# Kernel tail reworked: folding of the gathered-row sums, residual add, final norm and output store shared over TensorE, VectorE, ScalarE and GpSimd

A Trainium2 kernel in raw Bass, reviewed for correctness before it was run.

## The reference

~~~python
import jax, jax.numpy as jnp
from jax import lax
import numpy as np
D_MODEL = 1024
BATCH = 1
SEQ = 256
DEPTH = 1
GRID_W = 64
CTX_LEN = 256
EPS = 1e-6
GROUP_DIM = 64
CONV_GROUPS = 4
CONV_W = CONV_GROUPS * GROUP_DIM
CONV_K = 3
SGU_GROUPS = 4
SGU_W = SGU_GROUPS * GROUP_DIM
CHUNK = 128
NA_HEADS = 8
NA_HEAD_DIM = GROUP_DIM
NA_W = NA_HEADS * NA_HEAD_DIM
NA_KH = 8
NA_KW = 16
MIX_W = CONV_W + SGU_W + NA_W
IN_W = 3 * CONV_W + 2 * SGU_W + 3 * NA_W
PEER_HEADS = 8
PEER_NKEYS = 128
PEER_N = PEER_NKEYS * PEER_NKEYS
PEER_DKEY = 256
PEER_TOPK = 16
TOKEN_BLOCK = 128
kernel_name = "hybrid_conv_sgu_natten_peer_dit"
def rmsnorm(x, g):
    xf = x.astype(jnp.float32)
    y = xf * lax.rsqrt(jnp.mean(xf * xf, axis=-1, keepdims=True) + EPS)
    return (y * g.astype(jnp.float32)).astype(x.dtype)
def group_rmsnorm(y, g, groups):
    shp = y.shape
    y = rmsnorm(y.reshape(*shp[:-1], groups, shp[-1] // groups), g.reshape(groups, -1))
    return y.reshape(shp)
def split_proj(p):
    a = p[..., :3 * CONV_W]
    s = p[..., 3 * CONV_W:3 * CONV_W + 2 * SGU_W]
    qkv = p[..., 3 * CONV_W + 2 * SGU_W:]
    return a, s, qkv
def to_heads(qkv):
    b, t, _ = qkv.shape
    q, k, v = jnp.split(qkv, 3, axis=-1)
    return (q.reshape(b, t, NA_HEADS, NA_HEAD_DIM), k.reshape(b, t, NA_HEADS, NA_HEAD_DIM),
            v.reshape(b, t, NA_HEADS, NA_HEAD_DIM))
def short_conv_mixer(p, w):
    gate_b, gate_c, xin = jnp.split(p, 3, axis=-1)
    z = jnp.pad(gate_c * xin, ((0, 0), (1, 1), (0, 0)))
    conv = z[:, :-2] * w[0] + z[:, 1:-1] * w[1] + z[:, 2:] * w[2]
    return gate_b * conv
def spatial_gating_mixer(p, w_s, b_s, g_v):
    b, t, _ = p.shape
    u, v = jnp.split(jax.nn.gelu(p), 2, axis=-1)
    v = group_rmsnorm(v, g_v, SGU_GROUPS)
    v = v.reshape(b, t // CHUNK, CHUNK, SGU_GROUPS, GROUP_DIM)
    mixed = jnp.einsum('gpq,bnqgc->bnpgc', w_s, v) + b_s.T[None, None, :, :, None]
    return u * mixed.reshape(b, t, SGU_W)
def neighbourhood_attention(q, k, v, kc, vc, rpb):
    b, t, h, dh = q.shape
    rows = t // GRID_W
    kh = min(NA_KH, rows)
    scale = dh ** -0.5
    qg = q.reshape(b, rows, GRID_W, h, dh)
    kg = k.reshape(b, rows, GRID_W, h, dh)
    vg = v.reshape(b, rows, GRID_W, h, dh)
    cols = jnp.arange(GRID_W)
    col_start = jnp.clip(cols - NA_KW // 2, 0, GRID_W - NA_KW)
    col_idx = col_start[:, None] + jnp.arange(NA_KW)[None, :]
    rpb_c = rpb[:, :, col_idx - cols[:, None] + (NA_KW - 1)]
    def row_step(r):
        rs = jnp.clip(r - kh // 2, 0, rows - kh)
        q_r = lax.dynamic_index_in_dim(qg, r, axis=1, keepdims=False)
        k_n = lax.dynamic_slice_in_dim(kg, rs, kh, axis=1)[:, :, col_idx]
        v_n = lax.dynamic_slice_in_dim(vg, rs, kh, axis=1)[:, :, col_idx]
        bias = rpb_c[:, rs + jnp.arange(kh) - r + (NA_KH - 1)]
        s_loc = jnp.einsum('bqhd,biqjhd->bhqij', q_r, k_n) * scale
        s_loc = s_loc + jnp.transpose(bias, (0, 2, 1, 3))[None]
        s_ctx = jnp.einsum('bqhd,bkhd->bhqk', q_r, kc) * scale
        s = jnp.concatenate([s_loc.reshape(b, h, GRID_W, kh * NA_KW), s_ctx], axis=-1)
        pr = jax.nn.softmax(s.astype(jnp.float32), axis=-1).astype(v.dtype)
        p_loc = pr[..., :kh * NA_KW].reshape(b, h, GRID_W, kh, NA_KW)
        p_ctx = pr[..., kh * NA_KW:]
        return (jnp.einsum('bhqij,biqjhd->bqhd', p_loc, v_n)
                + jnp.einsum('bhqk,bkhd->bqhd', p_ctx, vc))
    out = lax.map(row_step, jnp.arange(rows))
    return jnp.transpose(out, (1, 0, 2, 3, 4)).reshape(b, t, h * dh)
def context_attention(qc, kc, vc):
    s = jnp.einsum('bqhd,bkhd->bhqk', qc, kc) * (NA_HEAD_DIM ** -0.5)
    pr = jax.nn.softmax(s.astype(jnp.float32), axis=-1).astype(vc.dtype)
    return jnp.einsum('bhqk,bkhd->bqhd', pr, vc).reshape(qc.shape[0], qc.shape[1], NA_W)
def merge_heads(y_conv, y_sgu, y_na, out_norm_g, w_out):
    y = jnp.concatenate([y_conv, y_sgu, y_na], axis=-1)
    return group_rmsnorm(y, out_norm_g, MIX_W // GROUP_DIM) @ w_out
def peer_ffn(h, w_q, sub_keys, u_tab, v_tab):
    n, d = h.shape
    blocks = h.reshape(n // TOKEN_BLOCK, TOKEN_BLOCK, d)
    def block_step(hb):
        q = (hb @ w_q).reshape(TOKEN_BLOCK, PEER_HEADS, 2, PEER_DKEY // 2)
        s = jnp.einsum('thpd,hpkd->thpk', q, sub_keys).astype(jnp.float32)
        top_s, top_i = lax.top_k(s, PEER_TOPK)
        cand_s = (top_s[:, :, 0, :, None] + top_s[:, :, 1, None, :]).reshape(TOKEN_BLOCK, PEER_HEADS, -1)
        cand_i = (top_i[:, :, 0, :, None] * PEER_NKEYS + top_i[:, :, 1, None, :]).reshape(TOKEN_BLOCK, PEER_HEADS, -1)
        best_s, best_pos = lax.top_k(cand_s, PEER_TOPK)
        expert = jnp.take_along_axis(cand_i, best_pos, axis=-1)
        g = jax.nn.softmax(best_s, axis=-1)
        act = jax.nn.gelu(jnp.einsum('thkd,td->thk', u_tab[expert], hb))
        wgt = g.astype(act.dtype) * act
        return jnp.einsum('thk,thkd->td', wgt, v_tab[expert])
    return lax.map(block_step, blocks).reshape(n, d)
def setup_inputs(seed: int = 0) -> dict:
    key = jax.random.key(seed)
    ks = jax.random.split(key, 21)
    D = D_MODEL
    def nrm(k, shape, s):
        return jax.random.normal(k, shape, jnp.float32) * s
    return {
        "x": nrm(ks[0], (BATCH, SEQ, D), 1.0),
        "c": nrm(ks[1], (BATCH, D), 1.0),
        "ctx": nrm(ks[2], (BATCH, CTX_LEN, D), 1.0),
        "c_ctx": nrm(ks[3], (D,), 1.0),
        "ada_w": nrm(ks[4], (DEPTH, D, 6 * D), 0.5 * D ** -0.5),
        "ada_b": nrm(ks[5], (DEPTH, 6 * D), 0.02),
        "norm1_g": 1.0 + nrm(ks[6], (DEPTH, D), 0.05),
        "w_in": nrm(ks[7], (DEPTH, D, IN_W), D ** -0.5),
        "conv_w": nrm(ks[8], (DEPTH, CONV_K, CONV_W), CONV_K ** -0.5),
        "sgu_w": nrm(ks[9], (DEPTH, SGU_GROUPS, CHUNK, CHUNK), CHUNK ** -0.5),
        "sgu_b": 1.0 + nrm(ks[10], (DEPTH, SGU_GROUPS, CHUNK), 0.1),
        "sgu_norm_g": 1.0 + nrm(ks[11], (DEPTH, SGU_W), 0.05),
        "na_rpb": nrm(ks[12], (DEPTH, NA_HEADS, 2 * NA_KH - 1, 2 * NA_KW - 1), 0.2),
        "out_norm_g": 1.0 + nrm(ks[13], (DEPTH, MIX_W), 0.05),
        "w_out": nrm(ks[14], (DEPTH, MIX_W, D), MIX_W ** -0.5),
        "norm2_g": 1.0 + nrm(ks[15], (DEPTH, D), 0.05),
        "peer_wq": nrm(ks[16], (DEPTH, D, PEER_HEADS * PEER_DKEY), D ** -0.5),
        "peer_subkeys": nrm(ks[17], (DEPTH, PEER_HEADS, 2, PEER_NKEYS, PEER_DKEY // 2), (PEER_DKEY // 2) ** -0.5),
        "peer_u": nrm(ks[18], (DEPTH, PEER_N, D), D ** -0.5),
        "peer_v": nrm(ks[19], (DEPTH, PEER_N, D), 0.5),
        "final_norm_g": 1.0 + nrm(ks[20], (D,), 0.05),
    }
def reference(x, c, ctx, c_ctx, ada_w, ada_b, norm1_g, w_in, conv_w, sgu_w, sgu_b, sgu_norm_g,
              na_rpb, out_norm_g, w_out, norm2_g, peer_wq, peer_subkeys, peer_u, peer_v,
              final_norm_g):
    b, t, d = x.shape
    xc = ctx
    for l in range(DEPTH):
        last = l == DEPTH - 1
        sh1, sc1, g1, sh2, sc2, g2 = jnp.split((jax.nn.silu(c) @ ada_w[l] + ada_b[l])[:, None, :], 6, axis=-1)
        csh1, csc1, cg1, csh2, csc2, cg2 = jnp.split(jax.nn.silu(c_ctx) @ ada_w[l] + ada_b[l], 6, axis=-1)
        h = rmsnorm(x, norm1_g[l]) * (1.0 + sc1) + sh1
        hc = rmsnorm(xc, norm1_g[l]) * (1.0 + csc1) + csh1
        a_l, s_l, qkv_l = split_proj(h @ w_in[l])
        a_c, s_c, qkv_c = split_proj(hc @ w_in[l])
        q, k, v = to_heads(qkv_l)
        qc, kc, vc = to_heads(qkv_c)
        y = merge_heads(short_conv_mixer(a_l, conv_w[l]),
                        spatial_gating_mixer(s_l, sgu_w[l], sgu_b[l], sgu_norm_g[l]),
                        neighbourhood_attention(q, k, v, kc, vc, na_rpb[l]),
                        out_norm_g[l], w_out[l])
        x = x + g1 * y
        h2 = rmsnorm(x, norm2_g[l]) * (1.0 + sc2) + sh2
        if last:
            x = x + g2 * peer_ffn(h2.reshape(-1, d), peer_wq[l], peer_subkeys[l], peer_u[l], peer_v[l]).reshape(x.shape)
        else:
            yc = merge_heads(short_conv_mixer(a_c, conv_w[l]),
                             spatial_gating_mixer(s_c, sgu_w[l], sgu_b[l], sgu_norm_g[l]),
                             context_attention(qc, kc, vc),
                             out_norm_g[l], w_out[l])
            xc = xc + cg1 * yc
            hc2 = rmsnorm(xc, norm2_g[l]) * (1.0 + csc2) + csh2
            f = peer_ffn(jnp.concatenate([h2.reshape(-1, d), hc2.reshape(-1, d)], axis=0),
                         peer_wq[l], peer_subkeys[l], peer_u[l], peer_v[l])
            n_lat = b * t
            x = x + g2 * f[:n_lat].reshape(x.shape)
            xc = xc + cg2 * f[n_lat:].reshape(xc.shape)
    return rmsnorm(x, final_norm_g)
_drawn_inputs = setup_inputs
def setup_inputs(seed=0):
    import zlib
    import numpy as np
    out = dict(_drawn_inputs(seed))
    spreads = {}
    factors = {'sgu_b': 4.66, 'sgu_norm_g': 6.662, 'na_rpb': 4.662, 'out_norm_g': 2.932, 'norm2_g': 2.743}
    for name, (base, spread) in spreads.items():
        noise = np.random.default_rng([zlib.crc32(name.encode()), seed]).standard_normal(out[name].shape)
        drawn = base * np.exp(spread * noise) if base else spread * noise
        out[name] = __import__('jax').numpy.asarray(drawn.astype(out[name].dtype))
    for name, factor in factors.items():
        out[name] = (out[name] * factor).astype(out[name].dtype)
    return out
~~~

## The kernel before

This version passed the check below.

Parts that the change does not touch are left out, as marked.

~~~python
from contextlib import ExitStack
import concourse.bass as bass
from concourse import mybir
F32 = mybir.dt.float32
F32R = mybir.dt.float32r
U32 = mybir.dt.uint32
ALU = mybir.AluOpType
ACT = mybir.ActivationFunctionType
AX = mybir.AxisListType
P = 128
D = 1024
KD = D // P
T = 256
TB = T // P
CTX = 256
KEYS = T + CTX
HEADS, HD = 8, 64
CONV_T = 2
SGU_G = 4
EPS = 1e-6
PH = 8
NK = 128
TOPK = 16
LISTS = 2 * PH
BLK = 256
RING = 4
SIDE = 2
NEG = -1.0e30
LOWEST = -3.0e38
SLOTS = 8
BANKS = 4
CHUNKS = NK
GT = 4
SUB = 32
SUBS = 3
ND = T - SUB * SUBS
ND1 = ND - P
ROWS = PH // 4 * TOPK
DOTS = SUBS * ROWS
GROUPS = ND // GT
MERGE = CHUNKS - GROUPS
A_AT = 8192
SCRATCH = (24576 - A_AT) // ND
EXP_AT = 56
TURN_AT = 72
EARLY = 32
GATHER = 4
WIDE_GATHER = 8
LATE = GROUPS - 1
OUT_BANKS = ((4, 3), (5, 3), (6, 2))
assert A_AT + CHUNKS * ND <= 28672 and EXP_AT < TURN_AT < MERGE
COL_C = 0
COL_ADA_B = COL_C + 2 * KD
COL_N1 = COL_ADA_B + 6 * KD
COL_N2 = COL_N1 + KD
COL_OG = COL_N2 + KD
COL_CONV = COL_OG + KD
COLS = COL_CONV + 3 * CONV_T
SH1, SC1, G1, SH2, SC2, G2 = range(6)
W_IN_BLOCKS = 11
OWN = (("w_in", 4), ("w_in", 3))
ASIDE = ("ada", 4 * G2)
# ... lines 63 to 166 left out
def blocks_of(steps):
# ... lines 168 to 184 left out
        mine = [m for m in early[:n] if m not in OWN and (m in side) == (b in side)]
        depth = SIDE if b in side else RING
        if b in OWN or len(mine) < depth:
            asked[b] = first_side if b in side else -1
        else:
            asked[b] = early.index(mine[-depth])
    early = sorted(early, key=lambda b: asked[b])
    out = early + out[out_first:]
    at = out.index(("w_q", RING - 1)) + 1
    out[at:at] = waiting
    out.insert(out.index(("w_q", 0)), ASIDE)
    first = out.index(("w_q", 0))
    second = [b for b in out[first:] if b not in waiting]
    return out, [[b for b in out if b not in second + side and b not in OWN and b != ASIDE], second, side]
LAST_TWO = (4 * SC2 + 2, 4 * SC2 + 3)
def row_slot(n):
    return n % GATHER if n < EARLY else (n - EARLY) % WIDE_GATHER
def row_pace(n):
    before_gates = DOTS - LATE
    if n < EARLY:
        return 10 + 6 * n // 5
    if n < before_gates:
        return row_pace(EARLY - 1) + (3 * (n - EARLY) + 3) // 2
    if n < before_gates + WIDE_GATHER:
        return row_pace(before_gates - 1) + n - before_gates + 1
    return None
def row_fill(n):
    return sum(row_slot(m) == row_slot(n) for m in range(n + 1))
def bank_uses(steps):
    place, used, turn = {}, [0] * 8, [0]
    def put(name, b):
# ... lines 216 to 282 left out
def build(nc, x_t, ctx_t, cols, rows, sgu_gain, final_gain, constants, sgu_wt, bias_mask, ada_w, w_in,
# ... lines 284 to 298 left out
    with ExitStack() as stack:
        def sbuf(name, shape, dtype=F32):
            return stack.enter_context(nc.sbuf_tensor(name, shape, dtype))
        def sem(name):
            return stack.enter_context(nc.semaphore(name))
        bank = [stack.enter_context(nc.psum_tensor(f"bank{b}", [P, 512], F32)) for b in range(8)]
        with ExitStack() as views:
            def view(name, size, dtype=F32R):
                return views.enter_context(nc.sbuf_tensor(name, [P, size], dtype))
# ... lines 308 to 321 left out
        A = sbuf("A", [P, 32768])
# ... lines 323 to 330 left out
        H = part(KD * KEYS).rearrange("p (k t) -> p k t", k=KD)
        H_lo = h_low[:, :].rearrange("p (k t) -> p k t", k=KD)
        C0 = part(KD * CTX).rearrange("p (k t) -> p k t", k=KD)
        YR = part(KD * T).rearrange("p (k t) -> p k t", k=KD)
        YS = part(KD * T).rearrange("p (k t) -> p k t", k=KD)
        cv_at = at[0]
        CV = part(6 * T).rearrange("p (k t) -> p k t", k=6)
        Z = part(CONV_T * (T + 2)).rearrange("p (k t) -> p k t", k=CONV_T)
        SU = part(2 * T).rearrange("p (k t) -> p k t", k=2)
        SV = part(TB * BLK).rearrange("p (b c) -> p b c", b=TB)
        Q = part(4 * T).rearrange("p (k t) -> p k t", k=4)
        K = part(4 * KEYS).rearrange("p (k t) -> p k t", k=4)
        V = part(4 * 512).rearrange("p (c n) -> p c n", c=4)
        PR = part(3 * KEYS).rearrange("p (b n) -> p b n", b=3)
        PT = part(3 * KEYS).rearrange("p (b c n) -> p b c n", b=3, c=4)
# ... lines 346 to 349 left out
        SVS = PT[:, 0, :, :].rearrange("p c n -> p (c n)").rearrange("p (b c) -> p b c", b=TB)
        sgb_row = PR[0:1, 0:2, :]
        g2_row = A[0:1, 12288:12288 + D]
        WR = part(RING * KD * BLK, 24576).rearrange("p (s k n) -> p s k n", s=RING, k=KD)
# ... lines 354 to 358 left out
        SQ = part(KD * KEYS, 15364).rearrange("p (k t) -> p k t", k=KD)
        YN = A[:, 2048:4096].rearrange("p (k t) -> p k t", k=KD)
        H2 = A[:, 4096:6144].rearrange("p (k t) -> p k t", k=KD)
        SK = A[:, 6144:8192].rearrange("p (l n) -> p l n", l=LISTS)
        QP = A[:, 8192:12288].rearrange("p (l t) -> p l t", l=LISTS)
        S = A[:, 28672:32768].rearrange("p (b l n) -> p b l n", b=TB, l=LISTS)
        BIG = A[:, 24576:26624]
        PICK = A[:, 24576:25600]
# ... lines 367 to 381 left out
        BM = bias[:, :, :].rearrange("p s d -> p (s d)").rearrange("p (h b n) -> p h b n", h=HEADS, b=TB)
# ... lines 383 to 398 left out
        OT = A[:, A_AT:A_AT + KD * ND].rearrange("p (m t) -> p m t", t=ND)
# ... lines 400 to 428 left out
        row_expert = sbuf("row_expert", [P, SUBS, ROWS], U32)
        row_gate = sbuf("row_gate", [P, SUBS, ROWS])
        row_dot = sbuf("row_dot", [P, SUBS, ROWS])
        con = sbuf("con", [P, 5 * P + 2 + SUB])
        ident, ones, group_ones, iota, row_ones = (con[:, n * P:(n + 1) * P] for n in range(5))
        row_pick = con[:, 5 * P:5 * P + 2]
        fold4 = con[:, 5 * P + 2:5 * P + 2 + SUB]
        colv = sbuf("colv", [P, COLS])
        csil = sbuf("csil", [P, KD, 32])
        exp_first = sbuf("exp_first", [P, 1])
        mod = sbuf("mod", [P, 5, KD, 2])
        gain1 = sbuf("gain1", [P, KD, 2])
        gain2 = sbuf("gain2", [P, KD])
        eps = sbuf("eps", [P, 1])
        gms = sbuf("gms", [P, 3, TB * SGU_G])
        nmax = sbuf("nmax", [P, HEADS * TB])
        psum_ = sbuf("psum_", [P, HEADS * TB])
        pinv = sbuf("pinv", [P, HEADS * TB])
        top_v = sbuf("top_v", [P, TB, 2, TOPK])
        top_i = sbuf("top_i", [P, TB, 2, TOPK], U32)
        gsum = sbuf("gsum", [P, 2, TB * PH])
        fsum = sbuf("fsum", [P, 3, TB * 2])
        consts_in, x_in, ctx_in, cols_in, gating_in, bias_in, subkeys_in, g2_row_in = map(
            sem, ("consts_in", "x_in", "ctx_in", "cols_in", "gating_in", "bias_in", "subkeys_in", "g2_row_in"))
        own_split = sem("own_split")
        aside_full = sem("aside_full")
        own_full = [sem(f"own_full{n}") for n in range(len(OWN))]
        ring_full = [[sem(f"ring{r}_full{s}") for s in range((RING, RING, SIDE)[r])] for r in range(3)]
        bank_full = [sem(f"bank_full{b}") for b in range(8)]
        bank_free = [sem(f"bank_free{b}") for b in range(8)]
        dve_done = sem("dve_done")
        weight_rounded, weight_split, h_full, h_rounded, ctx_ready = map(
            sem, ("weight_rounded", "weight_split", "h_full", "h_rounded", "ctx_ready"))
        query_split = sem("query_split")
        quarter_rounded, quarter_split, first_quarter_split = map(
            sem, ("quarter_rounded", "quarter_split", "first_quarter_split"))
        yn_rounded, yn_split = sem("yn_rounded"), sem("yn_split")
        x_summed, ctx_squared, ctx_summed = map(sem, ("x_summed", "ctx_squared", "ctx_summed"))
        silu_zero, silu_ready, sq_ready, root_ready, h_ready, mrow_ready = map(
            sem, ("silu_zero", "silu_ready", "sq_ready", "root_ready", "h_ready", "mrow_ready"))
        proj_ready, sv_ready, svroot_ready, svn_ready = map(
            sem, ("proj_ready", "sv_ready", "svroot_ready", "svn_ready"))
        nmax_ready, exp_ready, prob_ready, pt_ready = map(sem, ("nmax_ready", "exp_ready", "prob_ready", "pt_ready"))
        yr_ready, ys_ready, yroot_ready, yn_ready = map(sem, ("yr_ready", "ys_ready", "yroot_ready", "yn_ready"))
        h2_scaled = sem("h2_scaled")
        x1_ready, x1s_ready, h2_ready, h2_hi_ready, h2_split = map(
            sem, ("x1_ready", "x1s_ready", "h2_ready", "h2_hi_ready", "h2_split"))
        qp_ready, keys_ready = map(sem, ("qp_ready", "keys_ready"))
        eps_ready, gms_ready = sem("eps_ready"), sem("gms_ready")
        stage_full = [sem(f"stage_full{s}") for s in range(SLOTS)]
        u_read, v_read, a_made = map(sem, ("u_read", "v_read", "a_made"))
        expert_ready, gate_in, row_used, row_gelu = map(sem, ("expert_ready", "gate_in", "row_used", "row_gelu"))
        expert_in = [sem(f"expert_in{s}") for s in range(SUBS)]
# ... lines 482 to 528 left out
        def _(sp):
# ... lines 530 to 532 left out
            for n, (matrix, b) in enumerate(blocks):
# ... lines 534 to 551 left out
                if n == 2 * RING + 4:
                    sp.dma_start(sgb_row, rows[:, 0:2 * KEYS].rearrange("a (e n) -> a e n", e=2)).then_inc(gating_in, 16)
                    sp.dma_start(sg_gain, sgu_gain).then_inc(gating_in, 16)
                    sp.dma_start(swt, sgu_wt).then_inc(gating_in, 16)
                if (matrix, b) == ("w_q", PH - 1):
# ... lines 557 to 565 left out
                    for s in range(SUBS):
# ... lines 567 to 569 left out
                        for q in range(4):
                            sp.dma_start(h2_rows[q * SUB:(q + 1) * SUB, s, :],
                                         turned_tokens[ND1 + s * SUB:ND1 + (s + 1) * SUB, :]).then_inc(rows_laid, 16)
                if (matrix, b) == ("w_out", 0):
                    for last in rings[2][-SIDE:]:
# ... lines 575 to 579 left out
                if (matrix, b) == ("w_q", 0):
                    sp.wait_ge(yr_ready, 1)
                    sp.dma_start(g2_row, rows[:, 2 * KEYS:]).then_inc(g2_row_in, 16)
            with sp.Fori(1, CHUNKS // SLOTS) as i:
                for j in range(SLOTS):
                    sp.wait_ge(u_read, i * SLOTS + (j + 1 - SLOTS))
                    sp.dma_start(stage[j], peer_u_t[i * SLOTS + j]).then_inc(stage_full[j], 16)
            for j in range(SLOTS):
                sp.wait_ge(u_read, CHUNKS + j + 1 - SLOTS)
                sp.dma_start(stage[j], v_rows[j]).then_inc(stage_full[j], 16)
            with sp.Fori(1, CHUNKS // SLOTS) as i:
                for j in range(0, SLOTS, 2):
                    sp.wait_ge(v_read, i * SLOTS + (j + 1 - SLOTS))
                    sp.dma_start(stage[j], v_rows[i * SLOTS + j]).then_inc(stage_full[j], 16)
            sp.wait_ge(gates_done, GROUPS)
            sp.dma_start(fin, final_gain).then_inc(fin_in, 16)
            for n in range(2 * TB):
                tb, half = n // 2, slice(n % 2 * 512, n % 2 * 512 + 512)
                sp.wait_ge(out_ready, n + 1)
                sp.dma_start(out[tb * P:(tb + 1) * P, half], x1n[:, tb, half]).then_inc(stored, 16)
            sp.wait_ge(stored, 16 * 2 * TB)
        @block.tensor
        def _(pe):
            def weights(block_name):
                landed(pe, block_name)
                return raw(block_name)
            def split_weights(block_name):
                n = splits.index(block_name)
                if n < q0 + 3:
                    pe.wait_ge(weight_split, whole(n) - len(OWN))
                else:
                    pe.wait_ge(query_split, n - q0 - 2)
                return weight_hi[n], low(block_name)
            def contract3(o, lhs, rhs):
# ... lines 614 to 726 left out
            def score_pair(j):
# ... lines 728 to 735 left out
                for e in range(2):
                    pp = slice(HD * e, HD * e + HD)
                    pe.matmul(o[e][:, :], Q[pp, hp, tb * P:(tb + 1) * P], K[pp, hp, :], start=False, stop=True,
                              skip_group_check=True).then_inc(fill_sem(("scores", 2 * j + e)), 1)
            def turned_pair(j):
                for v in (2 * j, 2 * j + 1):
# ... lines 742 to 938 left out
            def v_chunk(c):
                pe.wait_ge(stage_full[c % SLOTS], 16 * (CHUNKS // SLOTS + c // SLOTS + 1))
                m = 0
                for b, count in OUT_BANKS:
                    for n in range(count):
                        mm = pe.matmul(bank[b][:, n * ND:(n + 1) * ND], stage[c % SLOTS][:, m * P:(m + 1) * P],
                                       A3[:, c, :], start=(c == 0 and n == 0), stop=(c == CHUNKS - 1),
                                       skip_group_check=True)
                        m += 1
                    if c == CHUNKS - 1:
                        mm.then_inc(out_full, 1)
                if c < CHUNKS - 1:
                    mm.then_inc(v_read, 1)
            pe.wait_ge(gated, GROUPS)
            pe.wait_ge(choice_t_ready, 2 * TB)
            for c in range(CHUNKS):
                if c >= MERGE and (c - MERGE) % 8 == 0:
                    pe.wait_ge(multiplied, c - MERGE + 8)
                v_chunk(c)
            pe.wait_ge(row_used, 2 * DOTS)
            pe.wait_ge(a_made, CHUNKS)
            for half in range(2):
                hh = slice(half * 512, half * 512 + 512)
                for s in range(SUBS):
                    rows = slice(ND1 + s * SUB, ND1 + (s + 1) * SUB)
                    pe.matmul(bank[2 + half][rows, :], fold4, sums[s][:, hh], start=True, stop=True,
                              tile_position=(0, ND1 + s * SUB))
            for half in range(2):
                for m in range(4 * half, 4 * half + 4):
                    if m == 0:
                        pe.wait_ge(act_out, 1)
                    elif m == 3:
                        pe.wait_ge(dve_out, 1)
                    elif m == 6:
                        pe.wait_ge(act_out, 2)
                    mm = pe.transpose(bank[half][:, m % 4 * P:(m % 4 + 1) * P], OT[:, m, 0:P], ident)
                mm.then_inc(folded, 1)
            for half in range(2):
                for m in range(4 * half, 4 * half + 4):
                    mm = pe.matmul(bank[2 + half][0:ND1, m % 4 * P:(m % 4 + 1) * P], OT[:, m, P:ND], ident,
                                   start=True, stop=True, tile_position=(0, 0))
                mm.then_inc(folded, 1)
        def probs_out(act, v):
            name = ("turned", v)
            o = full(act, name)
            act.activation(PT[:, v % 3, :, :].rearrange("p c n -> p (c n)"), o[:, :], ACT.Copy)\
               .then_inc(pt_ready, 1)
            act.wait_ge(pt_ready, v + 1)
            act.sem_inc(free_sem(name), 1)
        def group_root(act, m):
            name = ("group", m)
            o = full(act, name)
            if m >= 2:
                act.wait_ge(yn_ready, 2 * m - 2)
            act.activation(roots[m % 2], o[:, :], ACT.Sqrt, bias=eps[:, :], scale=1.0 / HD).then_inc(yroot_ready, 1)
        @block.scalar
        def _(act):
# ... lines 996 to 1005 left out
            def projection(b):
# ... lines 1007 to 1025 left out
                if b == 4:
                    act.activation(SVS, SV, ACT.Square).then_inc(sv_ready, 1)
                if b == 3:
                    act.wait_ge(gms_ready, 1)
                    act.activation(gms[:, 1, :], gms[:, 0, :], ACT.Sqrt, bias=eps[:, :], scale=1.0 / HD)\
                       .then_inc(svroot_ready, 1)
            def round_h2(k):
                act.wait_ge(h2_ready, k + 1)
                act.activation(h2_hi[:, k, :], H2[:, k, :], ACT.Copy).then_inc(h2_hi_ready, 1)
            ada_seen = 0
            for kind, n in steps:
                if kind == "split":
# ... lines 1038 to 1041 left out
                    landed(act, block_name)
                    act.activation(weight_hi[n], raw(block_name), ACT.Copy).then_inc(weight_rounded, 1)
                elif kind == "x_squares":
                    act.wait_ge(x_in, 16)
                    act.activation(SQ[:, :, 0:T], X1, ACT.Square).then_inc(sq_ready, 1)
                elif kind == "scaled_h":
                    round_h(0, (2 * n, 2 * n + 1))
                elif kind == "quarter":
# ... lines 1050 to 1055 left out
                    act.activation(weight_hi[splits.index(name)][:, kk, :], raw(name)[:, kk, :],
                                   ACT.Copy).then_inc(quarter_rounded, 1)
                elif kind == "yn_round" or kind == "yn":
                    for k in (n,) if kind == "yn_round" else (2 * n, 2 * n + 1):
                        act.wait_ge(yn_ready, k + 1)
                        act.activation(yn_hi[:, k, :], YN[:, k, :], ACT.Copy).then_inc(yn_rounded, 1)
                elif kind == "ctx_squares":
                    act.wait_ge(ctx_in, 16)
                    act.activation(SQ[:, :, T:KEYS], C0, ACT.Square).then_inc(ctx_squared, 1)
                elif kind == "context":
                    round_h(1)
# ... lines 1067 to 1070 left out
                elif kind == "ada":
                    o = full(act, (kind, n))
                    act.activation(mrow[:, ada_seen % 2, :], o[:, 0:BLK], ACT.Copy).then_inc(mrow_ready, 1)
                    ada_seen += 1
                    act.wait_ge(mrow_ready, ada_seen)
# ... lines 1076 to 1084 left out
                elif kind == "scores":
# ... lines 1086 to 1089 left out
                    act.activation(probs[n % 4], o[:, :], ACT.Exp, bias=nmax[:, n:n + 1],
                                   accum_out=psum_[:, n:n + 1]).then_inc(exp_ready, 1)
                    if n % 2 == 1:
                        for v in range(max(n - 3, 0), n + 1 if n == HEADS * TB - 1 else n - 1):
# ... lines 1094 to 1122 left out
                elif kind == "rows_turned":
                    o = full(act, (kind, n))
                    act.activation(turned_tokens[:, n * 512:(n + 1) * 512], o[:, :], ACT.Copy).then_inc(rows_copied, 1)
                    act.wait_ge(rows_copied, n + 1)
                    act.sem_inc(free_sem((kind, n)), 1)
# ... lines 1128 to 1133 left out
                elif kind == "keys":
                    o = full(act, (kind, n))
                    act.activation(S[:, :, 2 * n:2 * n + 2, :].rearrange("p b l n -> p b (l n)"),
                                   o[:, :].rearrange("p (b n) -> p b n", b=TB), ACT.Copy).then_inc(keys_ready, 1)
                    act.wait_ge(keys_ready, n + 1)
                    act.sem_inc(free_sem((kind, n)), 1)
            def gelu_chunk(j, c):
                act.wait_ge(u_read, c + 1)
                act.activation(A3[:, c, :], bank[j % BANKS][:, 0:ND], ACT.Gelu_apprx_tanh).then_inc(a_made, 1)
            def gelu_beside(j, n, reused=True):
                if reused:
                    act.wait_ge(multiplied, n - 1)
                act.wait_ge(u_read, n + (MERGE + 1))
                act.activation(gelu_buf[:, j % 2, :], bank[j % BANKS][:, 0:ND], ACT.Gelu_apprx_tanh)\
                   .then_inc(a_made, 1)
            def one2_squares(j, g, reused=True):
                if reused:
                    act.wait_ge(gates_done, g - 1)
# ... lines 1152 to 1161 left out
            for j in range(SLOTS):
                gelu_chunk(j, j)
            act.wait_ge(rows_laid, 16 * 4 * SUBS)
            with act.Fori(1, EXP_AT // SLOTS) as i:
                for j in range(SLOTS):
# ... lines 1167 to 1191 left out
                    gate_steps(i, j)
            gelu_beside(SLOTS - 1, GROUPS - 1)
            act.wait_ge(row_used, DOTS)
            act.activation(row_dot[:, :, :], row_dot[:, :, :], ACT.Gelu_apprx_tanh).then_inc(row_gelu, 1)
            with act.Fori(1, CHUNKS // SLOTS) as i:
                for j in range(1, SLOTS, 2):
                    act.wait_ge(v_read, i * SLOTS + (j + 1 - SLOTS))
                    act.dma_start(stage[j], v_rows[i * SLOTS + j]).then_inc(stage_full[j], 16)
            act.wait_ge(out_full, 1)
            act.activation(OT[:, 0:3, :].rearrange("p m t -> p (m t)"), bank[4][:, 0:3 * ND], ACT.Copy)\
               .then_inc(act_out, 1)
            act.wait_ge(out_full, 3)
            act.activation(OT[:, 6:8, :].rearrange("p m t -> p (m t)"), bank[6][:, 0:2 * ND], ACT.Copy)\
               .then_inc(act_out, 1)
            act.activation(fsum[:, 2, TB:TB + 1], eps[:, :], ACT.Sqrt)
            for tb in range(TB):
                for n in (2 * tb, 2 * tb + 1):
                    act.wait_ge(res_ready, n + 1)
                    act.activation(A[:, 12288 + n * 512:12288 + n * 512 + 512], x1n[:, tb, n % 2 * 512:n % 2 * 512 + 512], ACT.Square,
                                   accum_out=fsum[:, 0, n:n + 1]).then_inc(fsq_ready, 1)
                act.wait_ge(fsum_ready, tb + 1)
                act.activation(fsum[:, 2, tb:tb + 1], fsum[:, 1, tb:tb + 1], ACT.Sqrt, bias=eps[:, :], scale=1.0 / D)\
                   .then_inc(froot_ready, 1)
        def quarter_rest(eng, n):
            name, kk = ("w_out", n // 4), slice(n % 4 * 2, n % 4 * 2 + 2)
            slot = ring_of[name] % RING
            eng.wait_ge(quarter_rounded, n + 1)
            eng.tensor_tensor(WR_lo[:, slot, kk, :], WR[:, slot, kk, :],
                              weight_hi[splits.index(name)][:, kk, :].bitcast(F32), ALU.subtract)\
               .then_inc(first_quarter_split if n < 4 else quarter_split, 1)
        @block.vector
        def _(dve):
            chain = [0]
            def link(ins):
                chain[0] += 1
                ins.then_inc(dve_done, 1)
                dve.wait_ge(dve_done, chain[0])
            dve.memset(csil[:, :, :], 0.0).then_inc(silu_zero, 1)
            dve.memset(eps[:, :], EPS).then_inc(eps_ready, 1)
            dve.memset(Z[:, :, 0:1], 0.0)
            link(dve.memset(Z[:, :, T + 1:T + 2], 0.0))
            def modulation(s, name, first, last):
                o = full(dve, name)
                b = colv[:, COL_ADA_B + s * KD + first:COL_ADA_B + s * KD + last].unsqueeze(2)\
                    .broadcast_to([P, last - first, 2])
                link(dve.tensor_tensor(mod[:, s, first:last, :],
                                       o[:, 2 * first:2 * last].rearrange("p (k v) -> p k v", v=2), b, ALU.add))
                dve.sem_inc(free_sem(name), 1)
            def modulation_part(b):
# ... lines 1241 to 1250 left out
            def scale_one(part, k):
                h = H[:, k, part * T:(part + 1) * T]
                dve.tensor_scalar(h, h, gain1[:, k, part:part + 1], mod[:, SH1, k, part:part + 1], ALU.mult,
                                  ALU.add).then_inc(h_full, 1)
            def scale_context():
                for k in range(KD):
# ... lines 1257 to 1284 left out
            def softmax(j):
                for u in (2 * j, 2 * j + 1):
                    o = full(dve, ("scores", u))
                    dve.tensor_reduce(nmax[:, u:u + 1], o[:, :], AX.X, ALU.max, negate=True).then_inc(nmax_ready, 1)
                for v in (2 * j, 2 * j + 1):
                    dve.wait_ge(exp_ready, v + 1)
# ... lines 1291 to 1355 left out
            def name_experts(h):
# ... lines 1357 to 1370 left out
                dve.scalar_tensor_tensor(expert[:, cols], choice[:, 0, tb, cols], float(NK), choice[:, 1, tb, cols],
                                         ALU.mult, ALU.add).then_inc(expert_ready, 1)
            def row_dots(n):
                if n == 0:
                    dve.wait_ge(rows_laid, 16 * 4 * SUBS)
                s, c = n // ROWS, n % ROWS
                slot = row_slot(n)
                g = gathered[slot]
                dve.wait_ge(row_full[slot], 16 * row_fill(n))
                dve.tensor_tensor_reduce(g, g, h2_rows[:, s, :], 1.0, 0.0, ALU.mult, ALU.add, row_dot[:, s, c:c + 1])\
                   .then_inc(row_used, 1)
            def row_sums(n):
                s, c = (n - DOTS) // ROWS, (n - DOTS) % ROWS
# ... lines 1384 to 1386 left out
                if c == 0:
                    dve.tensor_scalar(sums[s][:, :], g, w, None, ALU.mult).then_inc(row_used, 1)
                else:
                    dve.wait_ge(row_used, n)
                    dve.scalar_tensor_tensor(sums[s][:, :], g, w, sums[s][:, :], ALU.mult, ALU.add)\
                       .then_inc(row_used, 1)
            rows_done = [0]
            def row(count=1):
# ... lines 1395 to 1401 left out
            def weigh_rows():
                dve.wait_ge(row_gelu, 1)
                dve.wait_ge(gate_in, 16 * 4 * SUBS)
                link(dve.tensor_tensor(row_gate[:, :, :], row_gate[:, :, :], row_dot[:, :, :], ALU.mult))
            for kind, n in steps:
# ... lines 1407 to 1441 left out
                elif (kind, n) == ("w_in", 3):
                    dve.wait_ge(sv_ready, 1)
                    dve.wait_ge(gating_in, 48)
                    groups = "p b (g c) -> p (b g) c"
                    dve.tensor_reduce(gms[:, 0, :], SVS.rearrange(groups, c=HD), AX.X, ALU.add).then_inc(gms_ready, 1)
                    dve.wait_ge(svroot_ready, 1)
                    link(dve.reciprocal(gms[:, 2, :], gms[:, 1, :]))
# ... lines 1449 to 1452 left out
                elif (kind, n) == ("w_in", 5):
# ... lines 1454 to 1458 left out
                    for tap in range(3):
# ... lines 1460 to 1466 left out
                        link(ins)
                    dve.tensor_tensor(YR[:, 0:2, :], YR[:, 0:2, :], CV[:, 0:2, :], ALU.mult).then_inc(yr_ready, 1)
                    dve.sem_inc(yr_ready, 1)
                elif kind == "score_pair":
# ... lines 1471 to 1495 left out
                elif kind == "stat2":
# ... lines 1497 to 1499 left out
                    LAG = 3
                    full(dve, ASIDE)
                    for k in range(KD + LAG):
                        if k < KD:
                            dve.scalar_tensor_tensor(H2[:, k, :], X1[:, k, :], gain2[:, k:k + 1], rinv[:, 0:T],
                                                     ALU.mult, ALU.mult).then_inc(h2_scaled, 1)
                        if k >= LAG:
                            dve.wait_ge(h2_hi_ready, k - LAG + 1)
# ... lines 1508 to 1596 left out
                    gate(g - 1, g - 1)
                    dve.wait_ge(gated, g)
                    multiply(g - 1, g - 1)
                if g:
                    row()
            dve.wait_ge(multiplied, GROUPS - 1)
            gate(GROUPS - 1, GROUPS - 1)
            dve.wait_ge(gated, GROUPS)
            multiply(GROUPS - 1, GROUPS - 1)
            row(DOTS - rows_done[0])
            weigh_rows()
            row(DOTS)
            assert rows_done[0] == 2 * DOTS
            dve.wait_ge(out_full, 2)
            dve.tensor_copy(OT[:, 3:6, :].rearrange("p m t -> p (m t)"), bank[5][:, 0:3 * ND]).then_inc(dve_out, 1)
            def residual(n):
                tb, half = n // 2, slice(n % 2 * 512, n % 2 * 512 + 512)
                tmp = A[:, 10240 + n * 512:10240 + n * 512 + 512]
                dve.wait_ge(folded, n + 1)
                link(dve.tensor_tensor(tmp, bank[n][:, :], g2b[:, half], ALU.mult))
                dve.tensor_tensor(x1n[:, tb, half], x1n[:, tb, half], tmp, ALU.add).then_inc(res_ready, 1)
            def final_sum(tb):
                dve.wait_ge(fsq_ready, 2 * tb + 2)
                dve.tensor_tensor(fsum[:, 1, tb:tb + 1], fsum[:, 0, 2 * tb:2 * tb + 1], fsum[:, 0, 2 * tb + 1:2 * tb + 2],
                                  ALU.add).then_inc(fsum_ready, 1)
            def final_norm(tb):
                dve.wait_ge(froot_ready, tb + 1)
                link(dve.reciprocal(fsum[:, 1, TB + tb:TB + tb + 1], fsum[:, 2, tb:tb + 1]))
                for half in (slice(0, 512), slice(512, D)):
                    dve.scalar_tensor_tensor(x1n[:, tb, half], x1n[:, tb, half], fsum[:, 1, TB + tb:TB + tb + 1],
                                             fin[:, half], ALU.mult, ALU.mult).then_inc(out_ready, 1)
            residual(0)
            residual(1)
            residual(2)
            final_sum(0)
            residual(3)
            dve.wait_ge(fin_in, 16)
            dve.wait_ge(res_ready, 2 * TB)
            final_norm(0)
            final_sum(1)
            final_norm(1)
        @block.gpsimd
        def _(pool):
            pool.wait_ge(ctx_squared, 1)
            for n, rows_left in enumerate((4, 2, 1)):
                if n:
                    pool.wait_ge(ctx_summed, n)
                pool.tensor_tensor(SQ[:, 0:rows_left, T:KEYS], SQ[:, 0:rows_left, T:KEYS],
                                   SQ[:, rows_left:2 * rows_left, T:KEYS], ALU.add).then_inc(ctx_summed, 1)
            for n in range(4, 16):
                quarter_rest(pool, n)
            for b in range(3):
                pool.wait_ge(x1s_ready, b + 1)
                pool.tensor_tensor(YS[:, 2 * b, :], YS[:, 2 * b, :], YS[:, 2 * b + 1, :], ALU.add).then_inc(x1s_added, 1)
            for n in range(q0 + 3, q0 + PH):
                slot = ring_of[splits[n]] % RING
                pool.wait_ge(weight_rounded, whole(n))
                pool.tensor_tensor(WR2_lo[:, slot], WR2[:, slot], weight_hi[n].bitcast(F32), ALU.subtract)\
                    .then_inc(query_split, 1)
            def gather(n):
                s, c, slot = n % DOTS // ROWS, n % ROWS, row_slot(n)
                before = [m for m in range(n) if row_slot(m) == slot]
                if before:
                    pool.wait_ge(row_used, before[-1] + 1)
                if row_pace(n):
                    pool.wait_ge(a_made, row_pace(n))
                pool.indirect_dma_start(gathered[slot], None, peer_u if n < DOTS else peer_v,
                                        bass.IndirectOffsetOnAxis(ap=row_expert[:, s, c:c + 1], axis=0))\
                    .then_inc(row_full[slot], 16)
            pool.wait_ge(a_made, 1)
            pool.memset(A3[:, MERGE:SCRATCH, :], 1.0).then_inc(ones_made, 1)
            for q in range(4):
                pool.wait_ge(expert_ready, q + 1)
                for s in range(SUBS):
                    pool.dma_start(row_expert[q * SUB:(q + 1) * SUB, s, :],
                                   expert[ND1 + s * SUB:ND1 + (s + 1) * SUB, q * ROWS:(q + 1) * ROWS])\
                        .then_inc(expert_in[s], 16)
            pool.wait_ge(rows_laid, 16 * 4 * SUBS)
            for n in range(EARLY):
                if n % ROWS == 0:
                    pool.wait_ge(expert_in[n // ROWS], 16 * 4)
                gather(n)
            pool.wait_ge(scratch_free, 1)
            pool.memset(A3[:, SCRATCH:CHUNKS, :], 1.0).then_inc(ones_made, 1)
            for n in range(EARLY, DOTS):
                if n % ROWS == 0:
                    pool.wait_ge(expert_in[n // ROWS], 16 * 4)
                gather(n)
            pool.wait_ge(choice_ready, TB)
            for s in range(SUBS):
                for q in range(4):
                    pool.dma_start(row_gate[q * SUB:(q + 1) * SUB, s, :],
                                   choice[ND1 + s * SUB:ND1 + (s + 1) * SUB, 2, TB - 1, q * ROWS:(q + 1) * ROWS])\
                        .then_inc(gate_in, 16)
            for n in range(DOTS, 2 * DOTS):
                gather(n)
def bias_places():
    import numpy as np
    grid_w, kh, kw = 64, 8, 16
    q = np.arange(T)
    r, c = q // grid_w, q % grid_w
    start = np.clip(c - kw // 2, 0, grid_w - kw)
    inside = (c[None, :] >= start[:, None]) & (c[None, :] < start[:, None] + kw)
    dr = r[None, :] - r[:, None] + kh - 1
    dc = np.where(inside, c[None, :] - c[:, None] + kw - 1, 0)
    return inside, dr, dc
def kernel(**inputs):
    import numpy as np
    import concourse.bacc as bacc
    from concourse.bass_utils import run_bass_kernel_spmd
    f = {k: np.asarray(v) for k, v in inputs.items()}
    one = {k: f[k][0] for k in f if k not in ("c", "c_ctx", "final_norm_g")}
# ... lines 1709 to 1721 left out
    constants = np.concatenate([np.eye(P), np.ones((P, P)), np.kron(np.eye(2), np.ones((HD, HD))),
                                np.tile(np.arange(P), (P, 1)), np.tile(pick[:, 0:1], (1, P)), pick[:, 0:2],
# ... lines 1724 to 1750 left out
    args = [nc.dram_tensor(k, v.shape, mybir.dt.from_np(v.dtype), kind="ExternalInput").ap()
            for k, v in arrays.items()]
    result = nc.dram_tensor("out_x", (T, D), F32, kind="ExternalOutput").ap()
# ... lines 1754 to 1757 left out
~~~

## The change

The change shortens the serial tail after the PEER value matmuls. TensorE folds the first two sub-blocks of gathered rows, and starts the output transposes, before the last sub-block has been summed. VectorE keeps the scaling of all four residual quarters, while GpSimd takes one residual add and the final-gain multiply for the second half of each token block. ScalarE then applies the reciprocal root to those halves, so VectorE normalises only the first halves and the stores alternate between two ready semaphores.

~~~diff
--- before.py
+++ after.py
@@ -196,8 +196,9 @@
     first = out.index(("w_q", 0))
     second = [b for b in out[first:] if b not in waiting]
     return out, [[b for b in out if b not in second + side and b not in OWN and b != ASIDE], second, side]
 LAST_TWO = (4 * SC2 + 2, 4 * SC2 + 3)
+POOL_ADDS = 1
 def row_slot(n):
     return n % GATHER if n < EARLY else (n - EARLY) % WIDE_GATHER
 def row_pace(n):
     before_gates = DOTS - LATE
@@ -451,8 +452,10 @@
         consts_in, x_in, ctx_in, cols_in, gating_in, bias_in, subkeys_in, g2_row_in = map(
             sem, ("consts_in", "x_in", "ctx_in", "cols_in", "gating_in", "bias_in", "subkeys_in", "g2_row_in"))
         own_split = sem("own_split")
         aside_full = sem("aside_full")
+        res_scaled, res_added, gained, root_turned, act_out_ready = map(
+            sem, ("res_scaled", "res_added", "gained", "root_turned", "act_out_ready"))
         own_full = [sem(f"own_full{n}") for n in range(len(OWN))]
         ring_full = [[sem(f"ring{r}_full{s}") for s in range((RING, RING, SIDE)[r])] for r in range(3)]
         bank_full = [sem(f"bank_full{b}") for b in range(8)]
         bank_free = [sem(f"bank_free{b}") for b in range(8)]
@@ -594,9 +597,12 @@
             sp.wait_ge(gates_done, GROUPS)
             sp.dma_start(fin, final_gain).then_inc(fin_in, 16)
             for n in range(2 * TB):
                 tb, half = n // 2, slice(n % 2 * 512, n % 2 * 512 + 512)
-                sp.wait_ge(out_ready, n + 1)
+                if n % 2:
+                    sp.wait_ge(act_out_ready, n // 2 + 1)
+                else:
+                    sp.wait_ge(out_ready, n // 2 + 1)
                 sp.dma_start(out[tb * P:(tb + 1) * P, half], x1n[:, tb, half]).then_inc(stored, 16)
             sp.wait_ge(stored, 16 * 2 * TB)
         @block.tensor
         def _(pe):
@@ -954,16 +960,16 @@
             for c in range(CHUNKS):
                 if c >= MERGE and (c - MERGE) % 8 == 0:
                     pe.wait_ge(multiplied, c - MERGE + 8)
                 v_chunk(c)
-            pe.wait_ge(row_used, 2 * DOTS)
+            def fold(s, half):
+                rows, hh = slice(ND1 + s * SUB, ND1 + (s + 1) * SUB), slice(half * 512, half * 512 + 512)
+                pe.matmul(bank[2 + half][rows, :], fold4, sums[s][:, hh], start=True, stop=True,
+                          tile_position=(0, ND1 + s * SUB))
             pe.wait_ge(a_made, CHUNKS)
-            for half in range(2):
-                hh = slice(half * 512, half * 512 + 512)
-                for s in range(SUBS):
-                    rows = slice(ND1 + s * SUB, ND1 + (s + 1) * SUB)
-                    pe.matmul(bank[2 + half][rows, :], fold4, sums[s][:, hh], start=True, stop=True,
-                              tile_position=(0, ND1 + s * SUB))
+            pe.wait_ge(row_used, 2 * DOTS - ROWS)
+            for s in range(SUBS - 1):
+                fold(s, 0)
             for half in range(2):
                 for m in range(4 * half, 4 * half + 4):
                     if m == 0:
                         pe.wait_ge(act_out, 1)
@@ -972,8 +978,12 @@
                     elif m == 6:
                         pe.wait_ge(act_out, 2)
                     mm = pe.transpose(bank[half][:, m % 4 * P:(m % 4 + 1) * P], OT[:, m, 0:P], ident)
                 mm.then_inc(folded, 1)
+            pe.wait_ge(row_used, 2 * DOTS)
+            fold(SUBS - 1, 0)
+            for s in range(SUBS):
+                fold(s, 1)
             for half in range(2):
                 for m in range(4 * half, 4 * half + 4):
                     mm = pe.matmul(bank[2 + half][0:ND1, m % 4 * P:(m % 4 + 1) * P], OT[:, m, P:ND], ident,
                                    start=True, stop=True, tile_position=(0, 0))
@@ -1203,16 +1213,34 @@
             act.wait_ge(out_full, 3)
             act.activation(OT[:, 6:8, :].rearrange("p m t -> p (m t)"), bank[6][:, 0:2 * ND], ACT.Copy)\
                .then_inc(act_out, 1)
             act.activation(fsum[:, 2, TB:TB + 1], eps[:, :], ACT.Sqrt)
-            for tb in range(TB):
-                for n in (2 * tb, 2 * tb + 1):
-                    act.wait_ge(res_ready, n + 1)
-                    act.activation(A[:, 12288 + n * 512:12288 + n * 512 + 512], x1n[:, tb, n % 2 * 512:n % 2 * 512 + 512], ACT.Square,
-                                   accum_out=fsum[:, 0, n:n + 1]).then_inc(fsq_ready, 1)
+            def squared(n):
+                if n == POOL_ADDS:
+                    act.wait_ge(res_added, 1)
+                else:
+                    act.wait_ge(res_ready, n + 1 - (n > POOL_ADDS))
+                tb, half = n // 2, slice(n % 2 * 512, n % 2 * 512 + 512)
+                act.activation(A[:, 12288 + n * 512:12288 + n * 512 + 512], x1n[:, tb, half], ACT.Square,
+                               accum_out=fsum[:, 0, n:n + 1]).then_inc(fsq_ready, 1)
+            def final_root(tb):
                 act.wait_ge(fsum_ready, tb + 1)
                 act.activation(fsum[:, 2, tb:tb + 1], fsum[:, 1, tb:tb + 1], ACT.Sqrt, bias=eps[:, :], scale=1.0 / D)\
                    .then_inc(froot_ready, 1)
+            def scaled_out(tb):
+                act.wait_ge(gained, tb + 1)
+                act.wait_ge(root_turned, tb + 1)
+                at = 10240 + (2 * tb + 1) * 512
+                act.activation(x1n[:, tb, 512:D], A[:, at:at + 512], ACT.Copy,
+                               scale=fsum[:, 1, TB + tb:TB + tb + 1]).then_inc(act_out_ready, 1)
+            squared(0)
+            squared(1)
+            squared(2)
+            final_root(0)
+            squared(3)
+            scaled_out(0)
+            final_root(1)
+            scaled_out(1)
         def quarter_rest(eng, n):
             name, kk = ("w_out", n // 4), slice(n % 4 * 2, n % 4 * 2 + 2)
             slot = ring_of[name] % RING
             eng.wait_ge(quarter_rounded, n + 1)
@@ -1608,31 +1636,37 @@
             row(DOTS)
             assert rows_done[0] == 2 * DOTS
             dve.wait_ge(out_full, 2)
             dve.tensor_copy(OT[:, 3:6, :].rearrange("p m t -> p (m t)"), bank[5][:, 0:3 * ND]).then_inc(dve_out, 1)
-            def residual(n):
+            def scaled_at(n):
+                return A[:, 10240 + n * 512:10240 + n * 512 + 512]
+            def scale_residual(n):
+                half = slice(n % 2 * 512, n % 2 * 512 + 512)
+                dve.wait_ge(folded, n + 1)
+                dve.tensor_tensor(scaled_at(n), bank[n][:, :], g2b[:, half], ALU.mult).then_inc(res_scaled, 1)
+            def add_residual(n):
                 tb, half = n // 2, slice(n % 2 * 512, n % 2 * 512 + 512)
-                tmp = A[:, 10240 + n * 512:10240 + n * 512 + 512]
-                dve.wait_ge(folded, n + 1)
-                link(dve.tensor_tensor(tmp, bank[n][:, :], g2b[:, half], ALU.mult))
-                dve.tensor_tensor(x1n[:, tb, half], x1n[:, tb, half], tmp, ALU.add).then_inc(res_ready, 1)
+                dve.wait_ge(res_scaled, n + 1)
+                dve.tensor_tensor(x1n[:, tb, half], x1n[:, tb, half], scaled_at(n), ALU.add).then_inc(res_ready, 1)
             def final_sum(tb):
                 dve.wait_ge(fsq_ready, 2 * tb + 2)
                 dve.tensor_tensor(fsum[:, 1, tb:tb + 1], fsum[:, 0, 2 * tb:2 * tb + 1], fsum[:, 0, 2 * tb + 1:2 * tb + 2],
                                   ALU.add).then_inc(fsum_ready, 1)
             def final_norm(tb):
                 dve.wait_ge(froot_ready, tb + 1)
-                link(dve.reciprocal(fsum[:, 1, TB + tb:TB + tb + 1], fsum[:, 2, tb:tb + 1]))
-                for half in (slice(0, 512), slice(512, D)):
-                    dve.scalar_tensor_tensor(x1n[:, tb, half], x1n[:, tb, half], fsum[:, 1, TB + tb:TB + tb + 1],
-                                             fin[:, half], ALU.mult, ALU.mult).then_inc(out_ready, 1)
-            residual(0)
-            residual(1)
-            residual(2)
+                dve.reciprocal(fsum[:, 1, TB + tb:TB + tb + 1], fsum[:, 2, tb:tb + 1]).then_inc(root_turned, 1)
+                dve.wait_ge(root_turned, tb + 1)
+                dve.scalar_tensor_tensor(x1n[:, tb, 0:512], x1n[:, tb, 0:512], fsum[:, 1, TB + tb:TB + tb + 1],
+                                         fin[:, 0:512], ALU.mult, ALU.mult).then_inc(out_ready, 1)
+            scale_residual(0)
+            add_residual(0)
+            scale_residual(POOL_ADDS)
+            scale_residual(2)
+            add_residual(2)
+            scale_residual(3)
             final_sum(0)
-            residual(3)
+            add_residual(3)
             dve.wait_ge(fin_in, 16)
-            dve.wait_ge(res_ready, 2 * TB)
             final_norm(0)
             final_sum(1)
             final_norm(1)
         @block.gpsimd
@@ -1689,8 +1723,20 @@
                                    choice[ND1 + s * SUB:ND1 + (s + 1) * SUB, 2, TB - 1, q * ROWS:(q + 1) * ROWS])\
                         .then_inc(gate_in, 16)
             for n in range(DOTS, 2 * DOTS):
                 gather(n)
+            pool.wait_ge(res_scaled, POOL_ADDS + 1)
+            tb, half = POOL_ADDS // 2, slice(POOL_ADDS % 2 * 512, POOL_ADDS % 2 * 512 + 512)
+            at = 10240 + POOL_ADDS * 512
+            pool.tensor_tensor(x1n[:, tb, half], x1n[:, tb, half], A[:, at:at + 512], ALU.add).then_inc(res_added, 1)
+            pool.wait_ge(fin_in, 16)
+            for tb in range(TB):
+                if tb == 0:
+                    pool.wait_ge(res_added, 1)
+                else:
+                    pool.wait_ge(res_ready, 2 * TB - 1)
+                at = 10240 + (2 * tb + 1) * 512
+                pool.tensor_tensor(A[:, at:at + 512], x1n[:, tb, 512:D], fin[:, 512:D], ALU.mult).then_inc(gained, 1)
 def bias_places():
     import numpy as np
     grid_w, kh, kw = 64, 8, 16
     q = np.arange(T)
~~~

## The check

The check is the build for the chip, then a run in the instruction-level simulator with its race detector on. The run must end, and the outputs must be finite and agree with the reference within bounds. The ways it can end:

A. it passes
B. a data race: two accesses to the same memory (SBUF, PSUM or DRAM) that nothing orders, a PSUM bank conflict among them
C. a semaphore race: a wait that different increments can meet, or an increment or clear that is not ordered with a wait and can change what the wait sees
D. deadlock or hang: instructions wait on each other for ever, whether the build finds the cycle, the simulator stops, or the run times out
E. NaN or inf turns up in an output or on the way
F. wrong values: finite, but they differ from the reference by more than the check allows
G. a read of memory that was never written or still holds another tile's data, or an access out of bounds
H. the build refuses the kernel: no space, an operand or instruction that the hardware rules do not allow, or a check of the builder such as low-precision accumulation
I. the chip stops the program with an error

## The review, before the run

**Fold order on TensorE.** `row_used` rises by one per row step: 96 for the dots, then 32 for each of the three sums. `pe.wait_ge(row_used, 2 * DOTS - ROWS)` is 160. Steps n = 96..127 build `sums[0]` and 128..159 build `sums[1]`, so 160 covers both. Only VectorE increments this semaphore. Step 160 may be issued behind step 159, but one engine completes in order, and `gather` already relies on that. `fold(2, 0)` and every `fold(s, 1)` come after the wait for 192.

**PSUM.** Folds write banks 2 and 3, and transposes write banks 0 and 1. Their earlier reader is the gelu on ScalarE, and `pe.wait_ge(a_made, CHUNKS)` (88 + 40 = 128) still precedes the first fold. Within bank 2 the order stays quadrants 1, 2, 3, then partitions 0:32. All are `start=True, stop=True` and nothing accumulates. `folded` reaches 1, 2, 3, 4 after banks 0, 1, 2, 3, matching `dve.wait_ge(folded, n + 1)`. VectorE reads a bank only after TensorE has moved past it.

**Residual counts.** `res_scaled` rises in the order 0, 1, 2, 3, so `n + 1` is right. `res_ready` now has three increments, from adds 0, 2 and 3. ScalarE waits 1 for square 0, 2 for square 2 and 3 for square 3, and uses `res_added` for square 1. GpSimd waits `2 * TB - 1` = 3 before block 1. All agree.

**Scratch in A.** `scaled_at(n)` spans 10240..12288, squares 12288..14336, OT 8192..9472, so they are disjoint. The old A3 readers finished before `folded`. GpSimd overwrites `scaled_at(1)` after its own add (`res_added`). It overwrites `scaled_at(3)` after VectorE's add read it (`res_ready` 3). ScalarE reads both behind `gained`.

**x1n.**
- GpSimd's add on block 0, second half, follows `res_scaled` 2, so it inherits VectorE's earlier ordering with the writer of `x1n`.
- `scaled_out` overwrites a half that GpSimd reads (`gained`) and that ScalarE squared earlier; `root_turned` depends on that square through `fsq_ready`, `fsum_ready` and `froot_ready`.
- The removed `dve.wait_ge(res_ready, 2 * TB)` guarded VectorE's read of its own add. `final_norm(0)` is now reached through `fsq_ready` ≥ 2 and `froot_ready`, which ScalarE produces only after seeing `res_ready` ≥ 1. `final_norm(1)` follows `fsq_ready` ≥ 4, after ScalarE saw 3.

**fsum.** The reciprocal writes column `TB + tb`. Both consumers wait on `root_turned`. Neighbouring columns used concurrently are disjoint.

**Deadlock.** VectorE issues both first-half adds and `scale_residual(3)` before `final_sum(0)`. That sum needs square 1, which needs GpSimd's add, which needs only `res_scaled` 2. Square 2 needs `res_ready` 2, issued before that sum. Square 3 precedes `scaled_out(0)`, so `final_sum(1)` cannot wait on it in a circle. `final_root(1)` needs `fsum_ready` 2, which does not depend on `scaled_out(0)`. GpSimd's row gathers precede its new work and do not wait on the tail.

**Stores.** n = 0, 2 wait `out_ready` 1, 2; n = 1, 3 wait `act_out_ready` 1, 2. Each semaphore has exactly two increments, and `stored` still reaches 64.

**Operand rules and numerics.** GpSimd touches only SBUF, as the Trainium skill's PSUM page requires. `ACT.Copy` with a [P, 1] `scale` fits the skill's ScalarE page, where scale may be a per-partition pointer. `(x·gain)·r` differs from `(x·r)·gain` only in rounding. `fin` is guarded by `fin_in` on both readers.

**Scope of names.** `at`, `tb` and `half` in the pool body are local and assigned before use. `rows` inside `fold` is local. Five more semaphores on top of the roughly 130 that the visible code implies stay below the 256 on the core, of which some are reserved.

**Least trust:** the new GpSimd access to `x1n`, whose first writer is in the omitted text and which is ordered through VectorE, together with the pointer scale on `ACT.Copy`. The in-place VectorE add already needed the first ordering, and `res_scaled` passes it on.

Chances: A 0.87, B 0.04, C 0.02, D 0.02, E 0.005, F 0.015, G 0.01, H 0.015, I 0.005.

Forecast: A

## The result

The version passed the check. It also gave the right result on a Trainium2 chip.

## Which parts matter

Each of these was run through the same check:

- the change without its part at lines 958 to 976 (from `pe.wait_ge(row_used, 2 * DOTS)`) of the kernel before: passed the check

## Why

The version passed in the simulator and gave the right result on a chip. The slips named below were not run.

**Early folds.** `row_used` counts 96 dot steps, then 32 steps for each of three sums. The wait `pe.wait_ge(row_used, 2 * DOTS - ROWS)` is for 160, which is reached only after `sums[0]` and `sums[1]` are complete. `fold(2, 0)` and all three `fold(s, 1)` stand after the wait for 192. Waiting for one more `ROWS` less would have let TensorE read `sums[1]` while VectorE still added to it. The version with the old fold order also passed, so the rest of the change does not depend on the new order.

**PSUM.** `pe.wait_ge(a_made, CHUNKS)` still stands before the first fold, so ScalarE's gelu reads of the shared banks are over. Each `folded` increment follows the last write of its bank, and `dve.wait_ge(folded, n + 1)` uses them in that order.

**A count that lost one producer.** `res_ready` now rises three times, from adds 0, 2 and 3. The expression `n + 1 - (n > POOL_ADDS)` gives 1, 2 and 3 for squares 0, 2 and 3. Square 1 waits on `res_added`. Left as `n + 1`, square 3 would wait for 4, which never comes, and the program would hang.

**Halves handed between engines.** GpSimd adds quarter 1 only after `res_scaled` 2. It then writes its gain product over `scaled_at(1)`, which it has read itself. For block 1 it waits for `res_ready` 3, so VectorE's add has finished reading `scaled_at(3)`. `scaled_out` waits for both `gained`, which ends GpSimd's read of `x1n`, and `root_turned`, which covers the scale. Without `gained`, ScalarE would race with GpSimd on the half and on its product.

**Same-engine dependences.** The old `link` calls here became waits on `res_scaled` and `root_turned`. `add_residual` still waits for its own product, and the first-half normalisation still waits for its own reciprocal. The removed `dve.wait_ge(res_ready, 2 * TB)` was redundant as ordering, and left at 4 it could no longer be met, since `res_ready` now ends at 3. `final_sum` waits on `fsq_ready`, and the squares come after the adds that they read.

**No cycle.** On VectorE, `scale_residual(POOL_ADDS)` precedes `final_sum(0)`. That sum waits for square 1, square 1 for GpSimd's add, and that add, which follows GpSimd's row gathers, for `res_scaled` 2. With the sum placed before that scale, the wait would close a cycle.

**Stores.** `out_ready` and `act_out_ready` each rise twice, and SP asks for 1 and 2 of each. Keeping the old `n + 1` on `out_ready` alone would have asked for 3 and hung.

**Memory.** `OT` ends at column 9472 of `A`. The products span 10240 to 12288 and the squares 12288 to 14336, so they are disjoint.

The runs do not test each new semaphore alone. The writer of `x1n` before the tail is in lines left out; the old VectorE add already depended on being ordered after it, and `res_scaled` passes that order to GpSimd.

## On a chip

A chip run is shown with the right result, but not how often it was repeated. A simulator pass alone is not a measurement of whether a dependent VectorE instruction reads stale data on silicon: the Trainium skill (page "VectorE: DVE Perf Modes") reports stale per-partition scalars between consecutive VectorE instructions without a semaphore. By the code, the waits on `res_scaled` and `root_turned` cover the places where `link` calls stood before.

## The review in hindsight

The forecast was right. The step that decided it was recounting the semaphores whose producers or waits had changed: three `res_ready` increments against waits of 1, 2 and 3, two increments each on `out_ready` and `act_out_ready`, and 160 against 192 on `row_used`. The review also showed that the removed `res_ready` wait was covered through `fsq_ready` and `froot_ready`.

One reason is weak. "Square 3 precedes `scaled_out(0)`, so `final_sum(1)` cannot wait on it in a circle" suggests that this order prevents a deadlock. `scaled_out(0)` needs `root_turned` 1 from `final_norm(0)`, which precedes `final_sum(1)` on VectorE, so the reverse order would make no circle either. One order that does matter is `scale_residual(POOL_ADDS)` before `final_sum(0)`. The review covers it by implication, since it puts `scale_residual(3)`, the fourth `res_scaled` increment, before `final_sum(0)`, but it does not name the VectorE line that must come first.

## What to carry to other kernels

When work moves from one engine to another, recount every semaphore that lost or gained a producer, and check each wait value against the new total and order of increments. When a buffer is handed on for reuse, look for a wait that covers its last reader as well as one that covers its last writer. When a wait is removed, name the chain of other waits that still covers the same read, including reads by the engine that wrote the data.
